# A change to a kernel

A Trainium2 kernel in Tile for eight cores. Each change is traced through the code before it is run; then its result is given, and at the end why.

## The inputs

From the reference program:

~~~python
D_MODEL = 1024
BATCH = 1
SEQ = 1024
DEPTH = 2
N_A_LAYERS = DEPTH // 2
N_B_LAYERS = DEPTH - N_A_LAYERS
RET_HEADS = 4
RET_QK_DIM = 256
RET_V_DIM = 512
RET_WIDTH = RET_HEADS * RET_V_DIM
RET_QK_WIDTH = RET_HEADS * RET_QK_DIM
RET_CHUNK = 128
ROPE_BASE = 10000.0
SB_HEADS = 8
SB_QK_DIM = 128
SB_V_DIM = 256
SB_QK_WIDTH = SB_HEADS * SB_QK_DIM
SB_WIDTH = SB_HEADS * SB_V_DIM
SB_BLOCK = 128
EPS = 1e-6
kernel_name = "yoco_retention_stickbreaking_hybrid"
_drawn_inputs = setup_float32
def setup_float32(seed: int = 0) -> dict:
    key = jax.random.key(0)
    ks = jax.random.split(key, 12)
    d = D_MODEL
    ret_in_cols = 2 * RET_QK_WIDTH + 2 * RET_WIDTH
    sb_in_cols = SB_QK_WIDTH + SB_WIDTH
    kv_cols = SB_QK_WIDTH + SB_WIDTH
    def gain(k, shape):
        return 1.0 + 0.02 * jax.random.normal(k, shape, jnp.float32)
    def dense(k, shape, fan_in):
        return jax.random.normal(k, shape, jnp.float32) * (fan_in ** -0.5)
    return {
        "x": jax.random.normal(ks[0], (BATCH, SEQ, d), jnp.float32),
        "ret_norm_pre": gain(ks[1], (N_A_LAYERS, d)),
        "ret_w_in": dense(ks[2], (N_A_LAYERS, d, ret_in_cols), d),
        "ret_w_out": dense(ks[3], (N_A_LAYERS, RET_WIDTH, d), RET_WIDTH),
        "ret_norm_post": gain(ks[4], (N_A_LAYERS, d)),
        "kv_norm": gain(ks[5], (d,)),
        "w_kv": dense(ks[6], (d, kv_cols), d),
        "sb_norm_pre": gain(ks[7], (N_B_LAYERS, d)),
        "sb_w_in": dense(ks[8], (N_B_LAYERS, d, sb_in_cols), d),
        "sb_w_out": dense(ks[9], (N_B_LAYERS, SB_WIDTH, d), SB_WIDTH),
        "sb_norm_post": gain(ks[10], (N_B_LAYERS, d)),
    }
def setup_float32(seed=0):
    import zlib
    import numpy as np
    out = dict(_drawn_inputs(seed))
    spreads = {}
    factors = {'ret_norm_post': 3.309, 'kv_norm': 4.223, 'sb_norm_pre': 4.375, 'sb_norm_post': 5.052}
    for name, (base, spread) in spreads.items():
        noise = np.random.default_rng([zlib.crc32(name.encode()), seed]).standard_normal(out[name].shape)
        drawn = base * np.exp(spread * noise) if base else spread * noise
        out[name] = __import__('jax').numpy.asarray(drawn.astype(out[name].dtype))
    for name, factor in factors.items():
        out[name] = (out[name] * factor).astype(out[name].dtype)
    return out
def setup_inputs():
    return {k: jnp.asarray(v).astype(jnp.bfloat16) for k, v in setup_float32(0).items()}
~~~

## The kernel

This version passes the check below.

~~~python
import math
import numpy as np
import concourse.bass as bass
from concourse import mybir
from concourse.libnrt import (
    TRN2_NUM_CORES_PER_NODE,
    PhysicalAddress,
    get_dma_mask_from_physical,
    logical_to_physical_core_id,
)
from concourse.kernels.custom_comms.operand import DstId, remote_transfer
AF = mybir.ActivationFunctionType
ALU = mybir.AluOpType
BF = mybir.dt.bfloat16
F32 = mybir.dt.float32
F16 = mybir.dt.float16
ET = mybir.EngineType
GROUPS = [list(range(8))]
EPS = 1e-6
def _h(a):
    return np.ascontiguousarray(a).astype(np.float16)
def input_shard_spec():
    return {}
def p2p(arm, sem, moves):
    c = arm.logical % 8
    me = arm.pa.phys
    todo = []
    for n, (d, src, dst) in enumerate(moves(c)):
        to = logical_to_physical_core_id(arm.logical - c + d, arm.node_id_4, trn_type="TRN2")
        todo.append((bin(get_dma_mask_from_physical(me, to)).count("1"), n, to, src, dst))
    each = 16 // len(todo)
    if sum(t[0] < 16 for t in todo) * each > 8:
        each //= 2
    taken, out = 0, []
    for _, _, to, src, dst in sorted(todo, key=lambda t: t[:2]):
        free = get_dma_mask_from_physical(me, to) & ~taken
        mask = sum(1 << e for e in [e for e in range(16) if free >> e & 1][:each])
        taken |= mask
        pa = PhysicalAddress.from_phys(to)
        out.append(remote_transfer(dst_ids=[DstId(rid=pa.rid, pnc=pa.pnc)], dma_engine_mask=mask, remote_sem=sem, src=src, dst=dst))
    return out
def kernel(tc, ins, outs):
    nc = tc.nc
    x_d = ins["x"][0]
    w_in = ins["ret_w_in"][0].rearrange("(k p) n -> p k n", p=128)
    w_out = ins["ret_w_out"][0].rearrange("(k p) n -> p k n", p=128)
    w_kv = ins["w_kv"].rearrange("(k p) n -> p k n", p=128)
    s_in = ins["sb_w_in"][0].rearrange("(k p) n -> p k n", p=128)
    inv = (1.0 / (10000.0 ** (np.arange(128, dtype=np.float32) / 128.0))).astype(np.float32)
    eye = np.eye(128, dtype=np.float32)
    jj, ii = np.meshgrid(np.arange(128), np.arange(128), indexing="ij")
    sb_mask = np.where(ii >= jj, 1.0, 0.0)
    pick = np.zeros((128, 240), np.float32)
    pick[np.arange(128), 112 + np.arange(128) % 16] = 1.0
    pick2 = np.zeros((128, 192), np.float32)
    pick2[np.arange(128), 64 + np.arange(128) % 64] = 1.0
    pick4 = (np.arange(128)[:, None] % 32 == np.arange(32)[None, :]).astype(np.float32)
    cst_d = nc.inline_tensor(_h(np.concatenate([eye, sb_mask, pick, pick2, pick4], 1)), name="c_cst")
    tab = np.zeros((8, 128, 4, 512), np.float32)
    for c in range(8):
        par, hd = c >> 1 & 1, 2 * (c >> 2) + (c & 1)
        pos = (128 * (2 * np.arange(4)[:, None] + par) + np.arange(128)[None, :]).reshape(-1)
        ang = inv[:, None] * pos[None, :].astype(np.float32)
        tab[c, :, 0] = 0.25 * np.cos(ang)
        tab[c, :, 1] = 0.25 * np.sin(ang)
        lg = np.log1p(-(2.0 ** (-5.0 - hd)))
        for n, shift in enumerate((0, 128 * (2 * par - 1))):
            dd = (256 * np.arange(4)[:, None] + shift + np.arange(128)[None, :]).reshape(1, -1) - np.arange(128)[:, None]
            tab[c, :, 2 + n] = np.where(dd >= 0, np.exp(lg * np.maximum(dd, 0)), 0.0)
    tab_d = nc.inline_tensor(_h(tab), name="c_tab")
    pid = nc.sync.partition_id()
    par = (pid >> 1) & 1
    hd = ((pid >> 2) & 1) * 2 + (pid & 1)
    with (
        tc.sbuf_pool(name="cst", bufs=1) as cp,
        tc.sbuf_pool(name="big", bufs=12) as bigp,
        tc.sbuf_pool(name="wk", bufs=1) as wp,
        tc.sbuf_pool(name="rot", bufs=2) as rp,
        tc.sbuf_pool(name="sm", bufs=4) as sp,
        tc.psum_pool(name="mm", bufs=5) as mmp,
        tc.psum_pool(name="tp", bufs=3) as tpp,
        tc.manual_schedule(engines={ET.PE, ET.DVE, ET.Activation, ET.Pool, ET.SP}),
    ):
        def mm_tile():
            return mmp.tile([128, 512], F32, name="mm")
        def tp_tile(dt=F16):
            return tpp.tile([128, 8, 128], dt, name="tp", tag="tp")
        cst = cp.tile([128, 720], F16, name="cst")
        nc.scalar.dma_start(out=cst[:], in_=cst_d[:, :])
        ident, smask, pick, pick2 = cst[:, 0:128], cst[:, 128:256], cst[:, 256:496], cst[:, 496:688]
        gr = [cp.tile([8 * n, 128], BF, name=f"gr{n}") for n in (1, 2)]
        nc.scalar.dma_start(out=gr[0][:], in_=ins["ret_norm_pre"][0].rearrange("(a p) -> a p", p=128))
        x_sb = bigp.tile([128, 4, 1024], BF, name="x_sb", tag="big")
        xT = bigp.tile([128, 8, 512], F16, name="xT", tag="big")
        wqk = bigp.tile([128, 2, 8, 256], BF, name="wqk", tag="big")
        for b in range(4):
            nc.sync.dma_start(out=x_sb[:, b, :], in_=x_d[bass.ds(par * 128 + 256 * b, 128), :])
            if b < 2:
                k = slice(4 * b, 4 * b + 4)
                nc.sync.dma_start(out=wqk[:, 1, k], in_=w_in[:, k, bass.ds(hd * 256 + 1024, 256)])
        for n, g in enumerate((ins["kv_norm"], ins["sb_norm_pre"][0])):
            nc.sync.dma_start(out=gr[1][8 * n:8 * n + 8, :], in_=g.rearrange("(a p) -> a p", p=128))
        wv = bigp.tile([128, 8, 512], BF, name="wv", tag="big")
        for k in (slice(0, 4), slice(4, 8)):
            nc.sync.dma_start(out=wv[:, k], in_=w_in[:, k, bass.ds(hd * 512 + 2048, 512)])
        tab = wp.tile([128, 4, 512], F16, name="tab")
        nc.sync.dma_start(out=tab[:], in_=tab_d[bass.ds(pid, 1)][0])
        nc.sync.dma_start(out=wqk[:, 0], in_=w_in[:, :, bass.ds(hd * 256, 256)])
        wg = bigp.tile([128, 8, 512], BF, name="wg", tag="big")
        nc.sync.dma_start(out=wg[:], in_=w_in[:, :, bass.ds(hd * 512 + 4096, 512)])
        x_own = wp.tile([128, 2, 512], BF, name="x_own")
        for a in range(2):
            for cc in range(2):
                nc.sync.dma_start(out=x_own[64 * cc:64 * cc + 64, a], in_=x_d[bass.ds(pid * 64 + 512 * a, 64), cc * 512:(cc + 1) * 512])
        wo = bigp.tile([128, 4, 1024], BF, name="wo", tag="big")
        ress = [wp.tile([128, 4, 1024], BF, name=f"res{a}") for a in range(2)]
        for a in range(2):
            nc.gpsimd.memset(ress[a][:], 0.0)
        mhalf = cp.tile([128, 8], F32, name="mhalf")
        nc.vector.memset(mhalf[:], -0.5)
        zeros = cp.tile([128, 1], F32, name="zeros")
        nc.vector.memset(zeros[:], 0.0)
        eps = cp.tile([128, 1], F32, name="eps")
        nc.vector.memset(eps[:], EPS)
        ones = cp.tile([128, 128], F16, name="ones")
        nc.vector.memset(ones[:], 1.0)
        def rsqrt(dst, mean, n=1):
            tmp = sp.tile([128, 8], F32, name="rs_tmp")
            nc.vector.tensor_scalar(tmp[:, 0:n], mean, EPS, None, op0=ALU.add)
            nc.gpsimd.tensor_tensor(dst, tmp[:, 0:n], mhalf[:, 0:n], op=ALU.pow)
        g2 = cp.tile([128, 128], F32, name="g2")
        for cc in range(2):
            nc.gpsimd.tensor_copy(g2[:, 64 * cc:64 * cc + 64], pick2[:, 64:128])
        g16 = cp.tile([128, 8, 16], F32, name="g16")
        nc.gpsimd.tensor_copy(g16[:], pick[:, 112:128].unsqueeze(1).to_broadcast([128, 8, 16]))
        g32 = cp.tile([128, 4, 32], F32, name="g32")
        nc.gpsimd.tensor_copy(g32[:], cst[:, 688:720].unsqueeze(1).to_broadcast([128, 4, 32]))
        def row_sums(st, n, parts=2, more=None):
            ps = tpp.tile([128, 512], F32, name="st", tag="tp")
            g = {2: g2[:], 4: g32[:].rearrange("p a b -> p (a b)"), 8: g16[:].rearrange("p a b -> p (a b)")}[parts]
            nc.tensor.matmul(ps[:, 0:n], lhsT=g, rhs=st, start=True, stop=more is None)
            if more is not None:
                nc.tensor.matmul(ps[:, 0:1], lhsT=g, rhs=more, start=False, stop=True)
            return ps[:, 0:n]
        wrm = rp.tile([128, 512], BF, name="wrm", tag="r00")
        nc.vector.memset(wrm[:], 0.0)
        wps = mm_tile()
        for _ in range(7):
            nc.tensor.matmul(wps[:], lhsT=wrm[:, 0:128], rhs=wrm[:], start=True, stop=True)
        identb = cp.tile([128, 128], BF, name="identb")
        nc.vector.tensor_copy(identb[:], ident)
        id32 = cp.tile([16, 16], F32, name="id32")
        nc.vector.tensor_copy(id32[:], cst[0:16, 0:16])
        gT = cp.tile([128, 24], F32, name="gT")
        def gain(n):
            rows = 8 * n + 8
            grh = cp.tile([rows, 128], F32, name=f"grh{n}")
            nc.vector.tensor_copy(grh[:], gr[n][:])
            return grh
        def gain_T(n, grh):
            rows, at = 8 * n + 8, 8 * n
            gps = mm_tile()
            nc.tensor.matmul(gps[:, 0:rows], lhsT=grh[:], rhs=id32[0:rows, 0:rows], start=True, stop=True)
            nc.vector.tensor_copy(gT[:, at:at + rows], gps[:, 0:rows])
        gain_T(0, gain(0))
        ssq = cp.tile([128, 4], F32, name="ssq")
        rx = cp.tile([128, 4], F32, name="rx")
        def x_square(b, eng):
            if eng == "act":
                junk = rp.tile([128, 1024], F16, name="junk")
                nc.scalar.activation(junk[:], x_sb[:, b, :], AF.Square, scale=1.0 / 32, accum_out=ssq[:, b:b + 1])
            else:
                t2 = rp.tile([128, 1024], F16, name="junkd", tag="t2")
                nc.vector.tensor_tensor_reduce(out=t2[:], in0=x_sb[:, b, :], in1=x_sb[:, b, :], scale=1.0 / 1024, scalar=0.0, op0=ALU.mult, op1=ALU.add, accum_out=ssq[:, b:b + 1])
        def x_transpose(b):
            s = slice(b * 128, (b + 1) * 128)
            lo, hi = tp_tile(BF), tp_tile(BF)
            for k in range(8):
                nc.tensor.transpose((lo if k < 5 else hi)[:, k, :], x_sb[:, b, k * 128:(k + 1) * 128], identb[:])
            nc.vector.tensor_tensor(xT[:, 0:5, s], lo[:, 0:5], gT[:, 0:5].unsqueeze(2).to_broadcast([128, 5, 128]), op=ALU.mult)
            for k in range(5, 8):
                nc.scalar.activation(xT[:, k, s], hi[:, k, :], AF.Copy, scale=gT[:, k:k + 1])
        def proj(n, ps, m, s=slice(0, 512), ks=range(8)):
            for k in ks:
                nc.tensor.matmul(ps[m][:, s], lhsT=wqk[:, n, k, m * 128:(m + 1) * 128], rhs=xT[:, k, s], start=(k == 0), stop=(k == 7))
        def rope(dst, ps):
            parts = []
            for m in range(2):
                for f in range(2):
                    a = rp.tile([128, 512], F16, name=f"r{m}{f}")
                    nc.vector.tensor_tensor(a[:], ps[m][:], csr[:, f, :], op=ALU.mult)
                    parts.append(a)
            nc.vector.tensor_tensor(dst[:, 0, :], parts[0][:], parts[3][:], op=ALU.subtract)
            nc.vector.tensor_tensor(dst[:, 1, :], parts[1][:], parts[2][:], op=ALU.add)
        kps = [mm_tile() for _ in range(2)]
        def proj_k(b, ks=range(8)):
            for m in range(2):
                proj(1, kps, m, slice(b * 128, b * 128 + 128), ks)
        x_transpose(0)
        x_transpose(1)
        proj_k(0, range(4))
        proj_k(0, range(4, 8))
        x_square(0, "act")
        x_square(1, "dve")
        proj_k(1, range(4))
        x_transpose(2)
        proj_k(1, range(4, 8))
        x_transpose(3)
        proj_k(2)
        x_square(2, "act")
        x_square(3, "dve")
        proj_k(3)
        kT = [wp.tile([128, 2, 512], F16, name=f"kT{n}", tag=f"kT{n}") for n in range(2)]
        vS = [wp.tile([128, 4, 512], F16, name=f"vS{n}", tag=f"vS{n}") for n in range(2)]
        qT = wp.tile([128, 2, 512], F16, name="qT", tag="qT")
        def v_proj(b):
            ps = mm_tile()
            for k in range(8):
                nc.tensor.matmul(ps[:], lhsT=xT[:, k, b * 128:(b + 1) * 128], rhs=wv[:, k, :], start=(k == 0), stop=(k == 7))
            nc.scalar.activation(vS[0][:, b, :], ps[:], AF.Copy, scale=rx[:, b:b + 1])
        rsqrt(rx[:], ssq[:], 4)
        diag = wp.tile([128, 4, 128], F16, name="diag", tag="ysA")
        nc.vector.tensor_tensor(diag[:], ident.unsqueeze(1).to_broadcast([128, 4, 128]), rx[:].unsqueeze(2).to_broadcast([128, 4, 128]), op=ALU.mult)
        v_proj(0)
        v_proj(1)
        rps = mm_tile()
        nc.tensor.matmul(rps[:], lhsT=ones[:], rhs=diag[:].rearrange("p a b -> p (a b)"), start=True, stop=True)
        csr = wp.tile([128, 2, 512], F32, name="csr", tag="csr")
        for m in range(2):
            nc.vector.tensor_tensor(csr[:, m, :], rps[:], tab[:, m, :], op=ALU.mult)
        rope(kT[0], kps)
        for b in range(2, 4):
            v_proj(b)
        with tc.collective(replica_groups=GROUPS, shared_outs=[kT[1][:], vS[1][:]], sems=3) as cc:
            passed = cc.remote_sem_update_broadcast(cc.sems[2]).ins
            for n, t in enumerate((kT, vS)):
                for arm in tc.SwitchCoreId([ET.Pool], n=TRN2_NUM_CORES_PER_NODE):
                    cc.remote_dma_fused(p2p(arm, cc.sems[n].sem, lambda c: [(c ^ 2, t[0][:], t[1][:])]))
            nc.gpsimd.memset(wo[0:1, 0, 0:1], 0.0)
            nc.sync.dma_start(out=wo[:], in_=w_out[:, bass.ds(hd * 4, 4), :])
            for n, t in enumerate((kT, vS)):
                cc.wait_inc(cc.sems[n], 16, acquire=[t[1][:]])
            cc.wait_inc(cc.sems[2], passed.remote_sem_inc(), acquire=[kT[1][:]])
        wkv = bigp.tile([128, 8, 512], BF, name="wkv", tag="big")
        wg2 = wp.tile([128, 8, 256], BF, name="wg2")
        gpost = cp.tile([128, 512], BF, name="gpost")
        wo2 = wp.tile([128, 2, 1024], BF, name="wo2")
        gpost2 = cp.tile([128, 512], BF, name="gpost2")
        gpost8 = cp.tile([128, 128], BF, name="gpost8")
        def load_first():
            nc.gpsimd.memset(gpost[0:1, 0:1], 0.0)
            for cc in range(2):
                nc.sync.dma_start(out=gpost[64 * cc:64 * cc + 64, :], in_=ins["ret_norm_post"][0:1, cc * 512:(cc + 1) * 512].to_broadcast([64, 512]))
            nc.sync.dma_start(out=wkv[:, :, 0:128], in_=s_in[:, :, bass.ds(pid * 128, 128)])
            nc.sync.dma_start(out=wkv[:, :, 128:256], in_=w_kv[:, :, bass.ds(pid * 128, 128)])
            nc.sync.dma_start(out=wkv[:, :, 256:512], in_=w_kv[:, :, bass.ds(pid * 256 + 1024, 256)])
        def load_second():
            nc.gpsimd.memset(wg2[0:1, 0, 0:1], 0.0)
            nc.sync.dma_start(out=wg2[:], in_=s_in[:, :, bass.ds(pid * 256 + 1024, 256)])
            nc.sync.dma_start(out=wo2[:], in_=ins["sb_w_out"][0][bass.ds(pid * 256, 256), :].rearrange("(k p) n -> p k n", p=128))
            for cc in range(2):
                nc.sync.dma_start(out=gpost2[64 * cc:64 * cc + 64, :], in_=ins["sb_norm_post"][0:1, cc * 512:(cc + 1) * 512].to_broadcast([64, 512]))
            for u in range(8):
                nc.sync.dma_start(out=gpost8[16 * u:16 * u + 16, :], in_=ins["sb_norm_post"][0:1, u * 128:(u + 1) * 128].to_broadcast([16, 128]))
        own_sq = cp.tile([128, 2], F32, name="own_sq")
        for a in range(2):
            junk = rp.tile([128, 512], F16, name="junk5", tag="junk")
            nc.scalar.activation(junk[:], x_own[:, a], AF.Square, scale=1.0 / 32, accum_out=own_sq[:, a:a + 1])
        own_ssq = cp.tile([128, 2], F32, name="own_ssq")
        sg = wp.tile([128, 4, 512], F16, name="sg", tag="sg")
        def gate_a(b, hook=None):
            ps = mm_tile()
            for k in range(8):
                nc.tensor.matmul(ps[:], lhsT=xT[:, k, b * 128:(b + 1) * 128], rhs=wg[:, k, :], start=(k == 0), stop=(k == 7))
                if hook and k == 4:
                    hook()
            nc.scalar.activation(sg[:, b, :], ps[:], AF.Silu, scale=rx[:, b:b + 1])
        qps = [mm_tile() for _ in range(2)]
        for m in range(2):
            proj(0, qps, m)
        rope(qT, qps)
        grh1 = gain(1)
        wkv_h = wkv[:].bitcast(F16)
        wg2_h = wg2[:].bitcast(F16)
        gate_a(0)
        ST = [[wp.tile([128, (4 - j) * 128], F16, name=f"ST{n}{j}") for j in range(4)] for n in range(2)]
        def scores(j, lo, hi):
            for n in range(2):
                ps = mm_tile()
                for m in range(2):
                    nc.tensor.matmul(ps[:, lo:hi], lhsT=kT[n][:, m, j * 128:(j + 1) * 128], rhs=qT[:, m, j * 128 + lo:j * 128 + hi], start=(m == 0), stop=(m == 1))
                nc.vector.tensor_tensor(ST[n][j][:, lo:hi], ps[:, lo:hi], tab[:, 2 + n, lo:hi], op=ALU.mult)
        scores(0, 0, 256)
        scores(1, 0, 128)
        ogs, ogTs, gn, mvs, rstd = {}, {}, {}, {}, {}
        def retain(b, hook=None):
            ps = mm_tile()
            for j in range(b + 1):
                if hook and j == 1:
                    hook()
                for n in range(2):
                    nc.tensor.matmul(ps[:], lhsT=ST[n][j][:, (b - j) * 128:(b - j + 1) * 128], rhs=vS[n][:, j, :], start=(j + n == 0), stop=(j == b and n == 1))
            gn[b] = ps
        def gn_stats(b):
            st = sp.tile([128, 6], F32, name="st")
            mvs[b] = sp.tile([128, 2], F32, name="mv")
            nc.vector.bn_stats(st[:], gn[b][:])
            nc.vector.bn_aggr(mvs[b][:], st[:])
        def gn_gate(b):
            mv = mvs[b]
            ogs[b] = rp.tile([128, 512], F16, name="og", tag="r01")
            nc.vector.scalar_tensor_tensor(ogs[b][:], gn[b][:], mv[:, 0:1], sg[:, b, :], op0=ALU.subtract, op1=ALU.mult)
            rstd[b] = sp.tile([128, 1], F32, name="rstd")
            rsqrt(rstd[b][:], mv[:, 1:2])
        ysn = [wp.tile([128, 2, 1024], F16, name=f"ysn{a}", tag=("ysA", "ysB")[a]) for a in range(2)]
        def og_transpose(b):
            tp = tp_tile()
            for k in range(4):
                nc.tensor.transpose(tp[:, k, :], ogs[b][:, k * 128:(k + 1) * 128], ident)
            ogTs[b] = rp.tile([128, 4, 128], F16, name="ogT", tag="r10")
            nc.scalar.copy(ogTs[b][:], tp[:, 0:4, :])
        def out_a(b, c, hook=None):
            ps = mm_tile()
            for k in range(4):
                if hook and k == 2:
                    hook()
                nc.tensor.matmul(ps[:], lhsT=ogTs[b][:, k, :], rhs=wo[:, k, c * 512:(c + 1) * 512], start=(k == 0), stop=(k == 3))
            o = ysn[b // 2][:, b % 2, c * 512:(c + 1) * 512]
            if c or b > 1:
                nc.scalar.activation(o, ps[:], AF.Copy, scale=rstd[b][:])
            else:
                nc.vector.tensor_scalar(o, ps[:], rstd[b][:], None, op0=ALU.mult)
        yb = bigp.tile([128, 2, 2, 1024], F16, name="yb", tag="big")
        uA = [bigp.tile([128, 8, 512], F16, name=f"uA{a}", tag="big") for a in range(2)]
        yg = wp.tile([128, 2, 512], F16, name="yg", tag="yg")
        h1 = wp.tile([128, 2, 512], F16, name="h1", tag="h1")
        uTs = [wp.tile([128, 8, 64], F16, name=f"uT{a}") for a in range(2)]
        def send_rows(cc, sem, a):
            def moves(c):
                h, pr = 2 * (c >> 2) + (c & 1), c >> 1 & 1
                at = 64 * (h & 1)
                return [(4 * u + 2 * pr + s, ysn[a][64 * s:64 * s + 64, u], yb[at:at + 64, a, h >> 1]) for u in range(2) for s in range(2)]
            for arm in tc.SwitchCoreId([ET.Pool], n=TRN2_NUM_CORES_PER_NODE):
                cc.remote_dma_fused(p2p(arm, sem.sem, moves))
        st3s, rys = {}, {}
        def h_sum(a):
            ps = [mm_tile() for _ in range(2)]
            for n in range(2):
                for u in range(2):
                    for cc in range(2):
                        nc.tensor.matmul(ps[n][64 * cc:64 * cc + 64, 0:256], lhsT=pick2[:, 64:128], rhs=yb[:, a, u, cc * 512 + n * 256:cc * 512 + n * 256 + 256], start=(u == 0), stop=(u == 1))
            st3s[a] = st3 = cp.tile([128, 4], F32, name=f"st3{a}")
            def times_gain(n):
                nc.vector.tensor_tensor(yg[:, a, n * 256:n * 256 + 256], ps[n][:, 0:256], gpost[:, n * 256:n * 256 + 256], op=ALU.mult)
            def square(n):
                junk = rp.tile([128, 512], F16, name="junk5", tag="junk")
                nc.scalar.activation(junk[:, 0:256], ps[n][:, 0:256], AF.Square, scale=1.0 / 32, accum_out=st3[:, 3 * n:3 * n + 1])
            times_gain(0)
            square(1)
            times_gain(1)
            square(0)
            j2 = rp.tile([128, 512], F16, name="j2", tag="r11")
            nc.vector.tensor_tensor_reduce(out=j2[:], in0=yg[:, a], in1=x_own[:, a], scale=2.0 / 1024, scalar=0.0, op0=ALU.mult, op1=ALU.add, accum_out=st3[:, 1:2])
            junk = rp.tile([128, 512], F16, name="junk5", tag="junk")
            nc.scalar.activation(junk[:], yg[:, a], AF.Square, scale=1.0 / 32, accum_out=st3[:, 2:3])
        def h_rows(a):
            nc.vector.scalar_tensor_tensor(h1[:, a], yg[:, a], rys[a][:], x_own[:, a], op0=ALU.mult, op1=ALU.add)
        def h_norm(a, ps, hook=None):
            rys[a] = ry = cp.tile([128, 1], F32, name=f"ry{a}")
            sm = sp.tile([128, 3], F32, name="sm")
            rsqrt(ry[:], ps[:, 0:1])
            nc.vector.tensor_copy(sm[:], ps)
            if hook:
                hook()
            hs = sp.tile([128, 2], F32, name="hs")
            nc.vector.tensor_scalar(hs[:, 0:1], sm[:, 2:3], ry[:], sm[:, 1:2], op0=ALU.mult, op1=ALU.add)
            nc.vector.tensor_scalar(hs[:, 1:2], hs[:, 0:1], ry[:], own_ssq[:, a:a + 1], op0=ALU.mult, op1=ALU.add)
            rh = sp.tile([128, 1], F32, name="rh")
            rsqrt(rh[:], hs[:, 1:2])
            h_rows(a)
            return rh
        def h_transpose(a, rh, hook=None):
            dg = rp.tile([128, 128], F16, name="dg")
            nc.vector.tensor_scalar(dg[:], ident, rh[:], None, op0=ALU.mult)
            if hook:
                hook()
            ps = [mm_tile() for _ in range(2)]
            for k in range(4):
                nc.tensor.matmul(ps[k // 2][:, k % 2 * 128:k % 2 * 128 + 128], lhsT=h1[:, a, k * 128:(k + 1) * 128], rhs=dg[:], start=True, stop=True)
            for n in range(2):
                ev = (nc.vector.tensor_copy, nc.scalar.copy)[n]
                ev(uTs[a][:].rearrange("p (c k) t -> p c k t", c=2)[:, :, 2 * n:2 * n + 2], ps[n][:, 0:256].rearrange("p (k c t) -> p c k t", k=2, c=2))
        def send_u(cc, sems, a):
            for g in range(2):
                inc = cc.remote_dma_broadcast_einops(uA[a][:, 4 * g:4 * g + 4].rearrange("p k (r t) -> p k r t", r=8), uTs[a][:, 4 * g:4 * g + 4], remote_sem=sems[g], repeat="R P k t -> S P k R t")
            return inc
        def wait_u(cc, sems, a, inc):
            for g in range(2):
                cc.wait_inc(sems[g], inc, acquire=[uA[a][:, 4 * g:4 * g + 4]])
        with tc.collective(replica_groups=GROUPS, shared_outs=[yb[:, 0]], sems=2) as cc:
            passed = cc.remote_sem_update_broadcast(cc.sems[1]).ins
            load_first()
            retain(0)
            gn_stats(0)
            gn_gate(0)
            retain(1)
            gn_stats(1)
            gate_a(1, lambda: og_transpose(0))
            gn_gate(1)
            out_a(0, 0)
            out_a(0, 1)
            og_transpose(1)
            gain_T(1, grh1)
            scores(0, 256, 512)
            scores(1, 128, 384)
            out_a(1, 0)
            out_a(1, 1)
            nc.vector.tensor_copy(own_ssq[:], row_sums(own_sq[:], 2))
            send_rows(cc, cc.sems[0], 0)
            load_second()
            cc.wait_inc(cc.sems[0], 16, acquire=[yb[:, 0]])
            cc.wait_inc(cc.sems[1], passed.remote_sem_inc(), acquire=[yb[:, 0]])
        def fold_qk(ks):
            for k in ks:
                nc.scalar.activation(wkv_h[:, k, 0:128], wkv[:, k, 0:128], AF.Copy, scale=gT[:, 16 + k:17 + k])
                nc.scalar.activation(wkv_h[:, k, 128:256], wkv[:, k, 128:256], AF.Copy, scale=gT[:, 8 + k:9 + k])
        with tc.collective(replica_groups=GROUPS, shared_outs=[uA[0][:, 0:4], uA[0][:, 4:8], yb[:, 1]], sems=4) as cc:
            passed = cc.remote_sem_update_broadcast(cc.sems[3]).ins
            gate_a(2)
            scores(2, 0, 256)
            scores(3, 0, 128)
            retain(2)
            gn_stats(2)
            h_sum(0)
            fold_qk(range(4))
            retain(3)
            rh = h_norm(0, row_sums(st3s[0][:, 0:3], 3, more=st3s[0][:, 3:4]), lambda: gn_gate(2))
            gate_a(3, lambda: og_transpose(2))
            out_a(2, 0, lambda: h_transpose(0, rh, lambda: gn_stats(3)))
            gn_gate(3)
            out_a(2, 1, lambda: og_transpose(3))
            out_a(3, 0)
            out_a(3, 1)
            for k in range(4, 8):
                nc.vector.tensor_scalar(wkv_h[:, k, 0:128], wkv[:, k, 0:128], gT[:, 16 + k:17 + k], None, op0=ALU.mult)
                nc.vector.tensor_scalar(wkv_h[:, k, 128:256], wkv[:, k, 128:256], gT[:, 8 + k:9 + k], None, op0=ALU.mult)
            for k in range(8):
                nc.vector.tensor_scalar(wkv_h[:, k, 256:512], wkv[:, k, 256:512], gT[:, 8 + k:9 + k], None, op0=ALU.mult)
            for k in range(8):
                nc.vector.tensor_scalar(wg2_h[:, k, :], wg2[:, k, :], gT[:, 16 + k:17 + k], None, op0=ALU.mult)
            kept = wp.tile([128, 1024], F16, name="kept", tag="qT")
            nc.vector.memset(kept[:, 0:896], 0.0)
            nc.vector.tensor_copy(kept[:, 896:1024], smask)
            warm = sp.tile([128, 1], F32, name="warm")
            nc.scalar.activation(warm[:], zeros[:], AF.Sigmoid)
            inc = send_u(cc, cc.sems[0:2], 0)
            send_rows(cc, cc.sems[2], 1)
            wait_u(cc, cc.sems[0:2], 0, inc)
            cc.wait_inc(cc.sems[2], 16, acquire=[yb[:, 1]])
            cc.wait_inc(cc.sems[3], passed.remote_sem_inc(), acquire=[yb[:, 1]])
        q2 = wp.tile([128, 1024], F16, name="q2", tag="kT0")
        k2 = wp.tile([128, 1024], F16, name="k2", tag="kT1")
        sgT = wp.tile([128, 2, 1024], F16, name="sgT", tag="sg")
        v2 = wp.tile([128, 8, 256], F16, name="v2", tag="vS0")
        def proj_b(a, parts, hook=None, at=5):
            s = slice(a * 512, (a + 1) * 512)
            ps = {n: mm_tile() for n in parts}
            for k in range(8):
                if hook and k == at:
                    hook()
                for n in parts:
                    w = wkv_h[:, k, n * 128:(n + 1) * 128] if n < 2 else wg2_h[:, k, (n - 2) * 128:(n - 1) * 128]
                    nc.tensor.matmul(ps[n][:], lhsT=w, rhs=uA[a][:, k, :], start=(k == 0), stop=(k == 7))
            return ps
        def qk_b(a, ps):
            s = slice(a * 512, (a + 1) * 512)
            nc.scalar.copy(q2[:, s], ps[0][:])
            nc.scalar.copy(k2[:, s], ps[1][:])
        def gate_b(a, ps):
            s = slice(a * 512, (a + 1) * 512)
            for e in range(2):
                sig = rp.tile([128, 512], F16, name="sig", tag="r10")
                nc.scalar.activation(sig[:], ps[2 + e][:], AF.Sigmoid)
                nc.vector.tensor_tensor(sgT[:, e, s], ps[2 + e][:], sig[:], op=ALU.mult)
        def v2_proj(t, hook=None):
            ps = mm_tile()
            for u in range(2):
                if hook and u:
                    hook()
                for k in range(8):
                    nc.tensor.matmul(ps[:, u * 256:(u + 1) * 256], lhsT=uA[t // 4][:, k, (t + u) % 4 * 128:((t + u) % 4 + 1) * 128], rhs=wkv_h[:, k, 256:512], start=(k == 0), stop=(k == 7))
            nc.scalar.copy(v2[:, t:t + 2, :], ps[:].rearrange("p (u f) -> p u f", u=2))
        scl = -1.0 / math.sqrt(128.0)
        nP, wS, oS, ysrc, wTs = {}, {}, {}, {}, {}
        ybr = [bigp.tile([128, 4, 1024], F16, name=f"ybr{a}", tag="big") for a in range(2)]
        def sb_scores(i):
            W = (i + 1) * 128
            if i in (7, 6, 5, 4, 3):
                nP[i] = bigp.tile([128, 2, 1024], F32, name="nP", tag="big")[:]
            elif i == 2:
                low = bigp.tile([128, 2, 1024], F32, name="nP", tag="big")
                nP[2], nP[1], nP[0] = low[:, :, 0:384], low[:, :, 384:640], low[:, :, 640:768]
            for lo in reversed(range(0, W, 512)):
                hi = min(lo + 512, W)
                ps = mm_tile()
                nc.tensor.matmul(ps[:, 0:hi - lo], lhsT=q2[:, i * 128:(i + 1) * 128], rhs=k2[:, lo:hi], start=True, stop=True)
                nc.scalar.activation(nP[i][:, 0, lo:hi], ps[:, 0:hi - lo], AF.Sigmoid, scale=scl)
        def sb_weights(i, hook=None):
            W = (i + 1) * 128
            n, P = nP[i][:, 0], nP[i][:, 1]
            rev = slice(W - 1, None, -1)
            nc.vector.tensor_tensor_scan(P[:, rev], data0=n[:, rev], data1=kept[:, 1023:1023 - W:-1] if W < 1024 else kept[:, ::-1], initial=1.0, op0=ALU.mult, op1=ALU.max)
            if hook:
                hook()
            if i < 4:
                w = wp.tile([128, W], F16, name=f"w{i}", tag=f"ST0{3 - i}")
            else:
                w = rp.tile([128, 1024], F16, name="w", tag="w")
            wS[i] = w
            nc.vector.memset(w[:, W - 1:W], 0.0)
            nc.vector.tensor_tensor(w[:, 0:W - 1], P[:, 1:W], P[:, 0:W - 1], op=ALU.subtract)
        def sb_transpose(i):
            w = wS[i]
            tp = tp_tile()
            for j in range(i, -1, -1):
                nc.tensor.transpose(tp[:, j, :], w[:, j * 128:(j + 1) * 128], ident)
            wTs[i] = rp.tile([128, 8, 128], F16, name="wT", tag="wT")
            nc.scalar.copy(wTs[i][:, 0:i + 1, :], tp[:, 0:i + 1, :])
        def sb_out(i):
            ps = mm_tile()
            for e in range(2):
                for j in range(i + 1):
                    nc.tensor.matmul(ps[:, e * 128:(e + 1) * 128], lhsT=v2[:, j, e * 128:(e + 1) * 128], rhs=wTs[i][:, j, :], start=(j == 0), stop=(j == i))
            oS[i] = rp.tile([128, 2, 128], F16, name="ogt")
            nc.vector.tensor_tensor(oS[i][:], ps[:, 0:256].rearrange("p (e t) -> p e t", e=2), sgT[:, :, i * 128:(i + 1) * 128], op=ALU.mult)
        def sb_y(i, hook=None):
            if i in (3, 1, 7, 5):
                ysrc[i // 2] = wp.tile([128, 2, 1024], F16, name="ysrc", tag=("ysA", "ysB")[i // 2 % 2])
            ys = ysrc[i // 2]
            chunks = [(0, 512), (512, 1024)] if i != 4 else [(0, 512), (512, 768), (768, 1024)]
            for n, (lo, hi) in enumerate(chunks):
                if hook and n == 2:
                    hook()
                ps = mm_tile()
                for e in range(2):
                    nc.tensor.matmul(ps[:, 0:hi - lo], lhsT=oS[i][:, e, :], rhs=wo2[:, e, lo:hi], start=(e == 0), stop=(e == 1))
                ev = nc.vector.tensor_copy if i == 4 and n or i > 4 and n == 0 else nc.scalar.copy
                ev(ys[:, i % 2, lo:hi], ps[:, 0:hi - lo])
        hfs = wp.tile([128, 2, 512], BF, name="hfs", tag="yg")
        outv = outs[0][0].rearrange("(i q) d -> q i d", q=128)
        def send_block(i):
            if i == 4:
                for s in (slice(0, 512), slice(512, 1024)):
                    cc.remote_dma_broadcast_einops(ybr[1][:, 0, s], ysrc[2][:, 0, s], remote_sem=cc.sems[4], rearrange="R (S p) f -> S (R p) f", sizes=dict(S=8, p=16))
                return None
            return cc.remote_dma_broadcast_einops(ybr[i // 4][:, i % 4], ysrc[i // 2][:, i % 2], remote_sem=cc.sems[i], rearrange="R (S p) f -> S (R p) f", sizes=dict(S=8, p=16))
        def announce(sems):
            for arm in tc.SwitchCoreId([ET.Pool], n=TRN2_NUM_CORES_PER_NODE):
                if arm.logical % 8:
                    me = DstId(rid=arm.pa.rid, pnc=arm.pa.pnc)
                    for sem in sems:
                        for _ in range(6):
                            cc.remote_dma_fused([remote_transfer(dst_ids=[me], dma_engine_mask=0xFFFF, remote_sem=sem.sem)])
        def sum_rows(blocks):
            for i in blocks:
                cc.wait_inc(cc.sems[i], inc, acquire=[ybr[i // 4][:, i % 4]])
            ps = tpp.tile([128, 512], F32, name="st", tag="tp")
            nb = len(blocks)
            w = 128 * nb
            for odd in range(2):
                for c in range(8 // nb):
                    for i in [i for i in blocks if i % 2 == odd]:
                        at = 64 * c + 32 * (i // 2) if nb == 4 else 32 * c
                        nc.tensor.matmul(ps[at:at + 32, 0:w], lhsT=pick[:, 112 - 16 * odd:144 - 16 * odd], rhs=ybr[i // 4][:, i % 4, c * w:(c + 1) * w], start=(odd == 0), stop=(odd == 1))
            return ps
        def std_inverse(dst, mean):
            std = sp.tile([128, 1], F32, name="std")
            nc.scalar.activation(std[:], mean, AF.Sqrt, bias=eps[:])
            nc.vector.reciprocal(dst, std[:])
        def finish_rows(blocks, sem, ps, hook=None):
            a, b0, nb = blocks[0] // 4, min(blocks) % 4, len(blocks)
            w = 128 * nb
            sq = sp.tile([128, 1], F32, name="sq")
            junk = rp.tile([128, 512], F16, name="junk5", tag="junk")
            nc.scalar.activation(junk[:, 0:w], ps[:, 0:w], AF.Square, scale=1.0 / 32, accum_out=sq[:])
            y2 = wp.tile([128, 512], F32, name="y2", tag="csr")
            nc.vector.tensor_tensor(y2[:, 0:w], ps[:, 0:w], gpost2[:] if nb == 4 else gpost4[:], op=ALU.mult)
            sums = []
            if hook:
                hook(lambda: sums.append(row_sums(sq[:], 1, 8 // nb)))
            else:
                sums.append(row_sums(sq[:], 1, 8 // nb))
            sums = sums[0]
            r2 = sp.tile([128, 1], F32, name="r2")
            if nb == 4:
                rsqrt(r2[:], sums)
            else:
                std_inverse(r2[:], sums)
            hf = hfs[:, sem % 2, 0:w]
            nc.vector.scalar_tensor_tensor(hf, y2[:, 0:w], r2[:], h1s[:, a] if nb == 4 else h1q[:], op0=ALU.mult, op1=ALU.add)
            res = ress[a][:, b0:b0 + nb]
            for arm in tc.SwitchCoreId([ET.Pool], n=TRN2_NUM_CORES_PER_NODE):
                cc.remote_dma_fused(p2p(arm, cc.sems[sem].sem, lambda c: [(0, hf[16 * nb * n + 16 * (i % nb):16 * nb * n + 16 * (i % nb) + 16], ress[a][16 * c:16 * c + 16, i % 4, w * n:w * n + w]) for i in blocks for n in range(8 // nb)]))
            cc.wait_inc(cc.sems[sem], 96, acquire=[res])
            with tc.If(pid == 0):
                nc.sync.dma_start(out=outv[:, min(blocks):min(blocks) + nb], in_=res)
        def finish_row(i, sem):
            cc.wait_inc(cc.sems[i], inc * (2 if i == 4 else 1), acquire=[ybr[i // 4][:, i % 4]])
            ps = mm_tile()
            for odd in range(2):
                for q in range(4):
                    u = 2 * q + odd
                    nc.tensor.matmul(ps[32 * q:32 * q + 32, 0:128], lhsT=pick[:, 112 - 16 * odd:144 - 16 * odd], rhs=ybr[i // 4][:, i % 4, u * 128:u * 128 + 128], start=(odd == 0), stop=(odd == 1))
            sq = sp.tile([128, 1], F32, name="sq")
            junk = rp.tile([128, 512], F16, name="junk5", tag="junk")
            nc.scalar.activation(junk[:, 0:128], ps[:, 0:128], AF.Square, scale=1.0 / 32, accum_out=sq[:])
            r2 = sp.tile([128, 1], F32, name="r2")
            sums = row_sums(sq[:], 1, 8)
            y2 = rp.tile([128, 128], F32, name="y28", tag="t2")
            nc.vector.tensor_tensor(y2[:], ps[:, 0:128], gpost8[:], op=ALU.mult)
            std_inverse(r2[:], sums)
            hf = rp.tile([128, 128], BF, name="hf8")
            nc.vector.scalar_tensor_tensor(hf[:], y2[:], r2[:], h1x[i % 2][:], op0=ALU.mult, op1=ALU.add)
            for arm in tc.SwitchCoreId([ET.Pool], n=TRN2_NUM_CORES_PER_NODE):
                cc.remote_dma_fused(p2p(arm, cc.sems[sem].sem, lambda c: [(0, hf[16 * u:16 * u + 16, :], ress[i // 4][16 * c:16 * c + 16, i % 4, 128 * u:128 * u + 128]) for u in range(8)]))
            res = ress[i // 4][:, i % 4]
            cc.wait_inc(cc.sems[sem], 96, acquire=[res])
            with tc.If(pid == 0):
                nc.sync.dma_start(out=outv[:, i], in_=res)
        with tc.collective(replica_groups=GROUPS, shared_outs=[uA[1][:, 0:4], uA[1][:, 4:8]], sems=2) as cc:
            qk_b(0, proj_b(0, (0, 1)))
            v2_proj(0, lambda: h_sum(1))
            for i in (3, 2, 1, 0):
                sb_scores(i)
            rh = h_norm(1, row_sums(st3s[1][:, 0:3], 3, more=st3s[1][:, 3:4]))
            v2_proj(2)
            ps = proj_b(0, (2, 3), lambda: h_transpose(1, rh), 2)
            sb_weights(3)
            sb_weights(2)
            gpost4 = wp.tile([128, 256], BF, name="gpost4", tag="ST11")
            for q in range(4):
                nc.sync.dma_start(out=gpost4[32 * q:32 * q + 32, :], in_=ins["sb_norm_post"][0:1, q * 256:(q + 1) * 256].to_broadcast([32, 256]))
            h1s = wp.tile([128, 2, 512], F16, name="h1s", tag="vS1")
            wait_u(cc, cc.sems[0:2], 1, send_u(cc, cc.sems[0:2], 1))
        def send_residual(cc, sem):
            for a in range(2):
                def moves(c):
                    i = 16 * (c // 2)
                    return [(4 * (c % 2) + n, h1[at + 16 * n:at + 16 * n + 16, a], h1s[at + i:at + i + 16, a]) for n in range(4) for at in (0, 64)]
                for arm in tc.SwitchCoreId([ET.Pool], n=TRN2_NUM_CORES_PER_NODE):
                    cc.remote_dma_fused(p2p(arm, sem.sem, moves))
        outs_l = [ybr[i // 4][:, i % 4] for i in range(8)] + [ress[0][:], ress[1][:, 2:4], ress[1][:, 1:2], ress[1][:, 0:1], h1s[:]]
        with tc.collective(replica_groups=GROUPS, shared_outs=outs_l, sems=14) as cc:
            passed = cc.remote_sem_update_broadcast(cc.sems[12]).ins
            sb_transpose(3)
            sb_weights(1)
            sb_weights(0)
            gate_b(0, ps)
            send_residual(cc, cc.sems[11])
            qk = proj_b(1, (0, 1), lambda: sb_transpose(2), 2)
            sb_out(3)
            sb_out(2)
            qk_b(1, qk)
            sb_transpose(1)
            sb_transpose(0)
            sb_y(3)
            inc = send_block(3)
            sb_scores(7)
            sb_out(1)
            sb_y(2)
            send_block(2)
            sb_out(0)
            sb_y(1)
            send_block(1)
            sb_weights(7)
            sb_y(0)
            send_block(0)
            sb_scores(6)
            cc.wait_inc(cc.sems[11], 24, acquire=[h1s[:]])
            cc.wait_inc(cc.sems[12], passed.remote_sem_inc(), acquire=[h1s[:]])
            h1x = [cp.tile([128, 128], F16, name=f"h1x{n}") for n in range(2)]
            h1q = wp.tile([128, 256], F16, name="h1q", tag="ST10")
            for q in range(4):
                at = 64 * (q // 2) + 32
                nc.sync.dma_start(out=h1q[32 * q:32 * q + 32, :], in_=h1s[at:at + 32, 1, q % 2 * 256:q % 2 * 256 + 256])
            for i in (5, 4):
                for u in range(8):
                    at = 64 * (u // 4) + 16 * (i % 4)
                    nc.sync.dma_start(out=h1x[i % 2][16 * u:16 * u + 16, :], in_=h1s[at:at + 16, 1, u % 4 * 128:u % 4 * 128 + 128])
            low = {}
            ps = proj_b(1, (2, 3), lambda: low.update(ps=sum_rows((3, 2, 1, 0))))
            sb_weights(6)
            finish_rows((3, 2, 1, 0), 8, low["ps"])
            announce(cc.sems[8:11] + cc.sems[13:14])
            gate_b(1, ps)
            sb_scores(5)
            v2_proj(4)
            sb_scores(4)
            sb_transpose(7)
            sb_weights(5)
            v2_proj(6)
            sb_transpose(6)
            sb_weights(4)
            sb_out(7)
            sb_transpose(5)
            nc.scalar.activation(warm[:], zeros[:], AF.Sqrt)
            sb_out(6)
            sb_y(7)
            send_block(7)
            sb_transpose(4)
            sb_y(6)
            send_block(6)
            sb_out(5)
            sb_out(4)
            sb_y(5)
            send_block(5)
            ps = sum_rows((7, 6))
            finish_rows((7, 6), 9, ps, lambda sums: (sb_y(4, sums), send_block(4)))
            finish_row(5, 10)
            finish_row(4, 13)
~~~

## The check

Each version is built for the chip and then run in the instruction-level simulator with its race detector on. The run must end, and the outputs must be finite and agree with the reference within bounds. A version can fail by a data race, a semaphore race, a deadlock, NaN or inf, wrong values, a read of memory that it has not written, or a refusal by the build. The simulator fills memory that was never written with NaN and refuses most reads of bytes that still belong to an earlier tile. Tile gives a tile its slot at its first write; tiles of one tag take their slots in the order in which the code first writes them, while other ready work may be reordered; a deadlock over slots is found when the kernel is built. The race detector takes semaphore waits and drains, with what follows from them, as order. Queue order serves between TensorE's matmuls and transposes, except in the row-tile case below; on another engine it does not order a compute instruction's write after an earlier compute instruction's read, whatever the distance. It also counts as data races, when nothing orders them, two engines on one PSUM bank and 32-partition quadrant, reads included; two matmuls from different row tiles of one tiling mode into one bank and quadrant; and two Pool instructions in which different Q7 cores both read or both write the same 16 partitions, the cores being counted from each operand's start partition. A wait on an engine's compute instruction covers its earlier compute instructions. Most reads of SBUF or PSUM bytes last written under another tensor's name are refused, padding included.

## Change 1, to the kernel above

~~~diff
--- before.py
+++ after.py
@@ -58,7 +58,7 @@
     cst_d = nc.inline_tensor(_h(np.concatenate([eye, sb_mask, pick, pick2, pick4], 1)), name="c_cst")
     tab = np.zeros((8, 128, 4, 512), np.float32)
     for c in range(8):
-        par, hd = c >> 1 & 1, 2 * (c >> 2) + (c & 1)
+        par, hd = c >> 2, c & 3
         pos = (128 * (2 * np.arange(4)[:, None] + par) + np.arange(128)[None, :]).reshape(-1)
         ang = inv[:, None] * pos[None, :].astype(np.float32)
         tab[c, :, 0] = 0.25 * np.cos(ang)
@@ -69,8 +69,8 @@
             tab[c, :, 2 + n] = np.where(dd >= 0, np.exp(lg * np.maximum(dd, 0)), 0.0)
     tab_d = nc.inline_tensor(_h(tab), name="c_tab")
     pid = nc.sync.partition_id()
-    par = (pid >> 1) & 1
-    hd = ((pid >> 2) & 1) * 2 + (pid & 1)
+    par = ((pid >> 2) & 1)
+    hd = (pid & 3)
     with (
         tc.sbuf_pool(name="cst", bufs=1) as cp,
         tc.sbuf_pool(name="big", bufs=12) as bigp,
@@ -235,7 +235,7 @@
             passed = cc.remote_sem_update_broadcast(cc.sems[2]).ins
             for n, t in enumerate((kT, vS)):
                 for arm in tc.SwitchCoreId([ET.Pool], n=TRN2_NUM_CORES_PER_NODE):
-                    cc.remote_dma_fused(p2p(arm, cc.sems[n].sem, lambda c: [(c ^ 2, t[0][:], t[1][:])]))
+                    cc.remote_dma_fused(p2p(arm, cc.sems[n].sem, lambda c: [(c ^ 4, t[0][:], t[1][:])]))
             nc.gpsimd.memset(wo[0:1, 0, 0:1], 0.0)
             nc.sync.dma_start(out=wo[:], in_=w_out[:, bass.ds(hd * 4, 4), :])
             for n, t in enumerate((kT, vS)):
@@ -337,7 +337,7 @@
         uTs = [wp.tile([128, 8, 64], F16, name=f"uT{a}") for a in range(2)]
         def send_rows(cc, sem, a):
             def moves(c):
-                h, pr = 2 * (c >> 2) + (c & 1), c >> 1 & 1
+                h, pr = c & 3, c >> 2
                 at = 64 * (h & 1)
                 return [(4 * u + 2 * pr + s, ysn[a][64 * s:64 * s + 64, u], yb[at:at + 64, a, h >> 1]) for u in range(2) for s in range(2)]
             for arm in tc.SwitchCoreId([ET.Pool], n=TRN2_NUM_CORES_PER_NODE):
~~~

### Trace

1. Hunks in order.
 - Table loop: `par, hd = c >> 2, c & 3`. It alters which positions and decay slices 2 to 5 of `tab` hold; shape is unchanged.
 - Runtime: `par = ((pid >> 2) & 1)`, `hd = (pid & 3)`. It moves the DRAM offsets of the `x_sb`, `wqk`, `wv`, `wg` and `wo` loads.
 - K/V exchange: destination `c ^ 2` becomes `c ^ 4`. It touches `kT[1]`, `vS[1]` and sems 0 and 1 of the first collective.
 - `send_rows`: `h, pr = c & 3, c >> 2`. It alters destinations, `yb` offsets and the engines on the row sems.

2. Table against runtime. c=0 gives par 0, hd 0; c=5 gives 1, 1; c=7 gives 1, 3. The runtime forms give the same pairs, and `tab_d[bass.ds(pid, 1)]` picks slice c. The offset `hd * 512 + 4096` peaks at 5632, plus 512 is 6144, equal to the 2·1024 + 2·2048 columns. `par * 128 + 256 * b` covers blocks 2b+par. These agree and stay in bounds.

3. Does the exchange still pair the right cores? The partner must have the same head and the other parity. c=1 is (0,1) and c^4=5 is (1,1). The shift `128 * (2 * par - 1)` is -128 for par 0, whose partner holds the later block, and +128 for par 1. The data meaning is right.

4. `send_rows`. For block b = 2a+u the global row is 512a + 256u + 128·pr + 64s, and `x_own` of core d starts at `pid * 64 + 512 * a`, so d = 4u+2·pr+s, as written. Core 6 gets rows from u=1, pr=1, s=0, so from senders 4, 5, 6 and 7 with h 0..3. Those land at `at` 0/64 and `h >> 1` 0/1, four disjoint places that fill `yb[:, a]`. Layout holds.

5. How much does each transfer raise its semaphore? `announce` sends 6 transfers with mask 0xFFFF onto a sem awaited at 96, so 16 each: one increment per engine in the mask. This matches the Trainium skill's DMA page, where each participating engine posts +1 and the full count means landed.

6. Which pairs have fewer than 16 engines in their mask? `p2p` halves `each` if `sum(t[0] < 16 for t in todo) * each > 8`. `get_dma_mask_from_physical` is not printed, so the constants of the passing version must decide.
 - Old exchange: one move, `each = 16 // 1 = 16`. A count below 16 would give 1·16 > 8 and `each = 8`, yet the wait is 16. So c and c^2 share a full mask.
 - `finish_rows`: 8 moves to core 0, `each = 2`, or 1 if the destination is narrow (8·2 > 8). The wait of 96 is 4·8·2 + 4·8·1, so four senders are narrow towards core 0.
 - `send_residual`: a core receives, per a, 2 moves from each of 4 same-parity senders. The wait of 24 is 12 per a, which is 2·2·2 + 2·2·1: two senders at `each` 2 and two at 1. A sender drops to 1 only with more than 4 narrow moves of 8.

7. Which grouping fits? Groups closed under ^2 with four members containing 0 are {0,1,2,3}, {0,2,4,6} or {0,2,5,7}. With {0,2,4,6}, sender 0 to 0..3 has 4 narrow moves, 4·2 = 8 is not above 8, so all stay at 2 and 32 arrives. {0,2,5,7} gives the same 32. With {0,1,2,3}, senders 0 and 2 have no narrow move and senders 4 and 6 have 8, giving 8+4 = 12 per a, 24 in all. So the halves are 0..3 and 4..7, and c to c^4 is narrow.

8. New exchange in `p2p`, core 0: `todo` has one entry, destination 4, count below 16. `each = 16`, then 1·16 > 8, so `each = 8`. The slice `[:each]` takes at most 8 engines. Core 4 therefore gets at most +8 on sem 0 and at most +8 on sem 1. Core 3 with 7, and the last, 7 with 3, are alike.

9. The waits are `cc.wait_inc(cc.sems[n], 16, acquire=[t[1][:]])`. Is there another source for sems 0 and 1? The entry broadcast goes to `cc.sems[2]`, and the loop over `(kT, vS)` issues one transfer per sem per core. Nothing supplies the other 8, so all eight cores stall before `scores` can read `kT[1]`.

10. Row sems: under the new map each sender has two destinations per half (`4 * u`), so 2·4 = 8 is not above 8 and `each` stays 4. Four senders give 16, matching the wait. Whether every free mask still offers 4 engines lies in the unprinted mask function.

11. Weighing: head and block bookkeeping is consistent throughout. The fault is the count of 8 against a wait of 16, on every core and schedule, and it comes before any wrong data could be consumed. Forecast: the kernel hangs at the first collective's waits.

Verdict before the run: it deadlocks (chance of passing: 5 in 100).

### Result

The version deadlocked.

~~~text
concourse.bass_interp.DeadlockException: Deadlock detected!
 Core 0 deadlocked waiting for Sem101 (collective_0_88), sem=8 is_ge 16 in instruction I-9101
 Core 0 deadlocked waiting for Sem120 (PE_88), sem=163 is_ge 184 in instruction I-781
 Core 3 deadlo
~~~

## Trying a fix

Steps 8 and 9 found it: on core 0, Sem101 of collective_0 stands at 8 and is awaited at 16, the narrow `c ^ 4` transfer's count. A repair must make `cc.wait_inc` in the `(kT, vS)` loop expect 8; `c ^ 4` itself is the change's purpose. The message is cut after core 0.

~~~diff
--- before.py
+++ after.py
@@ -240,5 +240,5 @@
             nc.sync.dma_start(out=wo[:], in_=w_out[:, bass.ds(hd * 4, 4), :])
             for n, t in enumerate((kT, vS)):
-                cc.wait_inc(cc.sems[n], 16, acquire=[t[1][:]])
+                cc.wait_inc(cc.sems[n], 8, acquire=[t[1][:]])
             cc.wait_inc(cc.sems[2], passed.remote_sem_inc(), acquire=[kT[1][:]])
         wkv = bigp.tile([128, 8, 512], BF, name="wkv", tag="big")
~~~

Each core receives exactly one transfer per semaphore, from its partner, on 8 engines, so 8 is the full count and no part of `kT[1]` or `vS[1]` is read early. The new risk is that a second fault was hidden: the row sends now have other senders, and two narrow destinations each need 4 free engines. Every sender still has two narrow destinations of four, as before the change, so their 16 should arrive. Passing is likely. Chance of passing: 88 in 100.

The patched version passed the check.

The run confirms that 8 is the full count on every core and that the row sends still bring their 16; no chip ran it. The patch cures the fault: the wait now equals what the partner's transfer posts, with all the data behind it. It adds no order and keeps the whole change. Expecting 8 was not the only possible repair: sending each tile as two transfers of half its bytes, each in a `remote_dma_fused` call of its own, would also reach 16 (not run). The printed message breaks off inside core 3's line, not after core 0's.

## Why change 1 failed

The deciding rule is in `p2p`: with one move, a destination whose mask has fewer than 16 engines halves `each`, and each engine used adds one count. The wait must therefore follow the destination. Before the change, `c ^ 2` kept a full mask, which made the constant right.

On a chip, the unpatched wait would likely hang too (not run); the Trainium skill's hang page lists unsatisfiable semaphore waits as a cause.

The trace in hindsight. Steps 6 to 9 decided it and hold. Recounted: 6144 columns; 4·8·2 + 4·8·1 = 96; 8+4 = 12 per a and 24 in all, against 32 for the other two groupings; 2·4 = 8, not above 8, in `send_rows`.

Steps 6 and 7 inferred the narrow pairs from constants, since `get_dma_mask_from_physical` is not printed, and assumed that full-mask cores form two groups of four. The failing run showed only that core 4's mask towards core 0 is narrow. The patched version passed with a wait of 8 on all eight cores. A full mask in either direction of a pair would have sent 16, with 8 increments that the wait did not count and that nothing orders, which the race detector reports, so the claim for every core is borne out.

Step 11 places the hang at the first collective's waits, which is not exact: `cc.wait_inc` itself holds no engine, and TensorE's stall sits at the first later reader of `kT[1]`, in `scores`. The doubt of step 10 is settled too: the row sends reached their declared 16 under the new map, so the free masks offered 4 engines to each destination.

To carry over. When a change re-pairs cores in a transfer whose engine count depends on the destination, recompute the increments per semaphore for the new pairs against the constant in the wait; an unprinted mask can often be inferred from the other waits' totals.
